# A change to a kernel

A Trainium2 kernel in Tile. Each change is traced through the code before it is run; then its result is given, and at the end why.

## The inputs

From the reference program:

~~~python
D_MODEL = 1024
BATCH = 1
SEQ = 128
DEPTH = 2
DEC_BATCH = 1
DEC_SEQ = 256
PAST_LEN = 128
GRID_W = 64
MIX_WIDTH = D_MODEL
A_WIDTH = MIX_WIDTH // 2
A_HEADS = 4
A_V_DIM = A_WIDTH // A_HEADS
A_QK_DIM = A_V_DIM // 2
B_WIDTH = MIX_WIDTH // 4
C_WIDTH = MIX_WIDTH - A_WIDTH - B_WIDTH
C_GROUPS = 4
C_GROUP_DIM = C_WIDTH // C_GROUPS
CHUNK = 128
CONV_W = 3
D_FF = 4 * D_MODEL
Q_BLOCK = 128
ROPE_BASE = 10000.0
ROPE_AXIS_DIM = A_QK_DIM // 2
IN_WIDTH = 3 * A_WIDTH + 3 * B_WIDTH + 2 * C_WIDTH
EPS = 1e-6
kernel_name = 'hybrid_diffattn_conv_chunkmlp_prefix_dit'
_drawn_inputs = setup_inputs
def setup_inputs(seed: int = 0) -> dict:
    key = jax.random.key(seed)
    ks = jax.random.split(key, 24)
    n = lambda k, s, sc: jax.random.normal(k, s, jnp.float32) * sc
    return {
        'x_prompt': n(ks[0], (BATCH, SEQ, D_MODEL), 1.0),
        'x_sample': n(ks[1], (DEC_BATCH, DEC_SEQ, D_MODEL), 1.0),
        'cache_k': n(ks[2], (DEC_BATCH, DEPTH, PAST_LEN, A_HEADS, 2 * A_QK_DIM), 1.0),
        'cache_v': n(ks[3], (DEC_BATCH, DEPTH, PAST_LEN, A_HEADS, A_V_DIM), 1.0),
        'c': n(ks[4], (DEC_BATCH, D_MODEL), 1.0),
        'c_ctx': n(ks[5], (D_MODEL,), 1.0),
        'w_mod': n(ks[6], (DEPTH, D_MODEL, 6 * D_MODEL), 0.5 * D_MODEL ** -0.5),
        'b_mod': n(ks[7], (DEPTH, 6 * D_MODEL), 0.02),
        'norm_mix': 1.0 + n(ks[8], (DEPTH, D_MODEL), 0.02),
        'norm_mlp': 1.0 + n(ks[9], (DEPTH, D_MODEL), 0.02),
        'w_in': n(ks[10], (DEPTH, D_MODEL, IN_WIDTH), D_MODEL ** -0.5),
        'lam_q1': n(ks[11], (DEPTH, A_QK_DIM), 0.1),
        'lam_k1': n(ks[12], (DEPTH, A_QK_DIM), 0.1),
        'lam_q2': n(ks[13], (DEPTH, A_QK_DIM), 0.1),
        'lam_k2': n(ks[14], (DEPTH, A_QK_DIM), 0.1),
        'subln': 1.0 + n(ks[15], (DEPTH, A_V_DIM), 0.02),
        'conv_w': n(ks[16], (DEPTH, CONV_W, B_WIDTH), CONV_W ** -0.5),
        'conv_b': n(ks[17], (DEPTH, B_WIDTH), 0.02),
        'w_s': n(ks[18], (DEPTH, C_GROUPS, CHUNK, CHUNK), CHUNK ** -0.5),
        'b_s': 1.0 + n(ks[19], (DEPTH, C_GROUPS, CHUNK), 0.02),
        'w_out': n(ks[20], (DEPTH, MIX_WIDTH, D_MODEL), MIX_WIDTH ** -0.5),
        'w_up': n(ks[21], (DEPTH, D_MODEL, D_FF), D_MODEL ** -0.5),
        'w_down': n(ks[22], (DEPTH, D_FF, D_MODEL), D_FF ** -0.5),
        'norm_final': 1.0 + n(ks[23], (D_MODEL,), 0.02),
    }
def setup_inputs(seed=0):
    import zlib
    import numpy as np
    out = dict(_drawn_inputs(seed))
    spreads = {}
    factors = {'norm_mix': 2.843,
     'norm_mlp': 4.576,
     'lam_q1': 6.32,
     'lam_k1': 6.1,
     'lam_q2': 7.442,
     'lam_k2': 8.0,
     'subln': 64.0,
     'conv_b': 24.869,
     'b_s': 25.344,
     'norm_final': 8.447,
     'cache_k': 8.0,
     'cache_v': 8.0}
    for name, (base, spread) in spreads.items():
        noise = np.random.default_rng([zlib.crc32(name.encode()), seed]).standard_normal(out[name].shape)
        drawn = base * np.exp(spread * noise) if base else spread * noise
        out[name] = __import__('jax').numpy.asarray(drawn.astype(out[name].dtype))
    for name, factor in factors.items():
        out[name] = (out[name] * factor).astype(out[name].dtype)
    return out
~~~

## The kernel

This version passes the check below. Parts that the changes do not touch are left out, as marked.

~~~python
import heapq
import math
from contextlib import ExitStack
import concourse.bass as bass
import concourse.tile as tile
from concourse import mybir
from concourse._compat import with_exitstack
F32 = mybir.dt.float32
F32R = mybir.dt.float32r
AF = mybir.ActivationFunctionType
ALU = mybir.AluOpType
AX = mybir.AxisListType
P = 128
DM = 1024
KT = DM // P
DEPTH = 2
TP = 128
TS = 256
T = TP + TS
NH = 4
GRID_W = 64
EPS = 1e-6
# ... lines 23 to 32 stand in the diff
    "later2": (4, 6),
    "spread": (2, 0),
    "final": (4, 3, 3, 3),
    "rstd": (3, 9),
# ... lines 37 to 48 left out
    "at12": (1, 1),
    "k0": (1, 1),
    "k1": (5, 5),
    "k2": (1, 3),
# ... lines 53 to 59 stand in the diff
    "cv0": (1, 3),
    "cv1": (2, 2),
# ... lines 62 to 77 stand in the diff
GROUPS = ((0, 0, TP), (1, TP, T))
S_BMOD, S_NMIX, S_NMLP, S_SUBLN, S_CW, S_CB = 0, 48, 56, 64, 65, 71
S_LAYER = 73
S_FINAL = DEPTH * S_LAYER
S_ALL = S_FINAL + KT
# ... lines 83 to 89 stand in the diff
    work = ctx.enter_context(tc.tile_pool(name="work", bufs=2))
    ps = ctx.enter_context(tc.tile_pool(name="ps", bufs=1, space=bass.MemoryType.PSUM))
# ... lines 92 to 101 stand in the diff
    bs = const.tile([P, DEPTH, 2, P], F32, name="bs")
    rp = const.tile([P, 2, TS], F32, name="rp")
    ones_d = const.tile([P, P], F32, name="ones_d")
    nc.vector.memset(ones_d, 1.0 / DM)
    sel = const.tile([P, 2], F32, name="sel")
    sh = const.tile([P, KT, 32], F32, name="sh")
# ... lines 108 to 112 left out
    nc.scalar.activation(se, c_sb, AF.Exp, scale=-1.0)
# ... lines 114 to 118 left out
    def start(gen, delay=0):
        clock[1] += 1
        heapq.heappush(queue, (clock[0] + delay, clock[1], gen))
    def step():
        _, _, gen = heapq.heappop(queue)
        wait = next(gen, None)
        if wait is not None:
            start(gen, wait)
    def go(gen):
        wait = next(gen, None)
        if wait is not None:
            start(gen, wait)
    def tick(n=1):
        for _ in range(n):
            clock[0] += 1
            while queue and queue[0][0] <= clock[0]:
                step()
# ... lines 136 to 139 left out
    def once(f, *args):
        f(*args)
        yield from ()
    def steps(gen, n, every):
        for i in range(n):
            next(gen, None)
            if i < n - 1:
                yield every
    ready = []
    state = {"chunk": 0}
    def raw_chunk(src):
        r = wpool.tile([P, 1024], F32, tag="raw", name="raw", bufs=6)
        nc.sync.dma_start(r, src)
        return r
    def refill(r=None):
        i = state["chunk"]
        if i == wall.shape[0]:
            return
        state["chunk"] = i + 1
        if r is None:
            r = raw_chunk(wall[i])
        hi = wpool.tile([P, 1024], F32R, tag="whi", name="whi", bufs=4)
        lo = wpool.tile([P, 1024], F32R, tag="wlo", name="wlo", bufs=4)
        ready.append((hi, lo))
        nc.scalar.copy(hi, r)
        yield 2
        nc.vector.tensor_sub(lo, r, hi.bitcast(F32))
    def chunk():
        return ready.pop(0)
    def acc_tile(name="acc"):
# ... lines 170 to 177 stand in the diff
        mm(out, wh[wsl], al[asl], start=False, stop=False)
        mm(out, wl[wsl], ah[asl], start=False, stop=last)
    modv = [const.tile([P, 6, KT, 2], F32, name=f"modv{d}") for d in range(DEPTH)]
    amix = [const.tile([P, KT, 2], F32, name=f"amix{d}") for d in range(DEPTH)]
    amlp = [const.tile([P, KT, 2], F32, name=f"amlp{d}") for d in range(DEPTH)]
    def mod_done(d, v, base, dts=slice(0, KT)):
# ... lines 184 to 187 left out
        if v in (1, 4):
            nc.vector.scalar_tensor_tensor(
# ... lines 190 to 193 left out
                ALU.add,
                ALU.mult,
            )
    def mod_products():
# ... lines 198 to 209 stand in the diff
                            mm(
                                pm[32 * j : 32 * j + 32, own],
                                sct[:, kt, :],
                                w[:, (4 * k + j) * width : (4 * k + j + 1) * width],
# ... lines 214 to 221 stand in the diff
    hh = const.tile([P, KT, TE], F32R, name="hh")
    hl = const.tile([P, KT, TE], F32R, name="hl")
    cb = const.tile([P, 2, DM], F32, name="cb")
    rows = const.tile([P, 256], F32R, name="rows")
    pick = const.tile([P, 4, 2], F32R, name="pick")
    def spread_silu():
        part = work.tile([P, 2, KT, 32], F32, name="part", tag="e")
# ... lines 229 to 239 left out
        for g in range(2):
            out = cb[:, g].rearrange("p (k j c) -> p j k c", k=KT, j=4)
            for j in (0, 2):
                pb = misc_tile("pb")
# ... lines 244 to 260 left out
    products = mod_products()
    sums = mod_sums()
    stat = {}
    def stat_tile(dt, eng=nc.gpsimd):
        sq = temp("sq")
        nc.scalar.activation(sq, x[:, dt, :], AF.Square)
        if dt == 0:
            stat["sq0"] = sq
        elif dt == 1:
            stat["acc"] = work.tile([P, T], F32, name="sacc", bufs=1)
            nc.vector.scalar_tensor_tensor(stat["acc"], stat["sq0"], 8.0 * EPS, sq, ALU.add, ALU.add)
        else:
            eng.tensor_add(stat["acc"], stat["acc"], sq)
    def rsqrt_refined(y, a, ms):
        nc.vector.tensor_mul(a, y, y)
        nc.vector.scalar_tensor_tensor(a, a, -0.5, ms, ALU.mult, ALU.mult)
        nc.vector.scalar_tensor_tensor(y, a, 1.5, y, ALU.add, ALU.mult)
# ... lines 278 to 284 stand in the diff
        yield 2
        a = work.tile([P, T], F32, name="rtmp", tag="rtmp", bufs=1)
        rsqrt_refined(y, a, pm[:, 0:T])
# ... lines 288 to 308 stand in the diff
    def scaled_high(dt, scale):
        for g, a, b in GROUPS:
            nc.scalar.activation(hh[:, dt, a:b], x[:, dt, a:b], AF.Identity, scale=scale[:, dt, g : g + 1])
    def scaled_low(dt, scale):
        for g, a, b in GROUPS:
            nc.vector.scalar_tensor_tensor(
                hl[:, dt, a:b], x[:, dt, a:b], scale[:, dt, g : g + 1], hh[:, dt, a:b].bitcast(F32),
                ALU.mult, ALU.subtract,
            )
    def shift_columns(shift):
        nc.scalar.copy(hh[:, :, T:TE], shift)
        nc.vector.tensor_sub(hl[:, :, T:TE], shift, hh[:, :, T:TE].bitcast(F32))
    def residual(dt, pacc, gate):
        for g, a, b in GROUPS:
            nc.vector.scalar_tensor_tensor(
                x[:, dt, a:b], pacc[:, a:b], gate[:, dt, g : g + 1], x[:, dt, a:b], ALU.mult, ALU.add
            )
# ... lines 326 to 333 stand in the diff
            yield 1
            scaled_low(dt, scale)
            stat_tile(dt)
        elif last:
            yield 1
            stat_tile(dt)
            final_scale(dt)
    def proj_tiles(a, n=1, cols=T, name="acc", order=tuple(range(KT)), later=0, make=acc_tile):
        w = [chunk() for _ in range(n)]
        pt = [make(name) for _ in range(n)]
        for i0, kt in enumerate(order):
            for i in range(n):
                mm3(pt[i][:, 0:cols], w[i], a, (slice(None), slice(kt * P, kt * P + P)),
                    (slice(None), kt, slice(0, cols)), i0 == 0, i0 == KT - 1)
                tick()
        for _ in range(n):
            start(refill(), later) if later else go(refill())
        return pt if n > 1 else pt[0]
    def proj_tokens(a, width):
# ... lines 353 to 355 left out
        per = 1024 // width
        for c in range(KT // per):
            wh, wl = chunk()
            for i in range(per):
                kt = c * per + i
                cols = slice(i * width, i * width + width)
                for tt in range(T // P):
                    ah = a[0][:, kt, tt * P : tt * P + P]
                    al = a[1][:, kt, tt * P : tt * P + P]
                    o = out[tt]
                    mm(o, ah, wh[:, cols], start=(kt == 0 and tt % n == 0), stop=False)
                    mm(o, ah, wl[:, cols], start=False, stop=False)
                    mm(o, al, wh[:, cols], start=False, stop=(kt == KT - 1 and (tt % n == n - 1 or tt == 2)))
                    if width == 512 or tt < 2:
# ... lines 370 to 396 stand in the diff
        li = 0.8 - 0.6 * math.exp(-0.3 * d)
        lv = work.tile([P, 4, 64], F32, name="lv", tag="e")
        nc.sync.dma_start(lv, lam[d])
        yield 2
        pr = work.tile([P, 2, 64], F32, name="lpr", bufs=1)
# ... lines 402 to 410 left out
    for d in range(DEPTH):
        lay = d * S_LAYER
        wt = {name: waits[d] for name, waits in WAIT.items() if len(waits) == DEPTH}
        a = (hh, hl)
        bias = work.tile([P, 2 * NPRE[d], 2], F32, name=f"bias{d}", bufs=1)
        def evict(i):
            h = i // 2
            if i % 2 == 0:
                for g, s0, s1, off in KSEG:
                    nc.vector.tensor_mul(k_t[:, h, off : off + s1 - s0], pre[i][:, s0:s1], stat["rstd"][:, s0:s1])
            else:
                nc.vector.scalar_tensor_tensor(
                    q_t[:, h], pre[i][:, 0:T], 0.125, stat["rstd"], ALU.mult, ALU.mult
                )
        def mixer_tiles():
            mix = wpool.tile([P, HALF * T], F32, tag="hidL", name="mix")
            return (
                mix[:, 0:1152].rearrange("p (h t) -> p h t", h=3),
                mix[:, 1152:2688].rearrange("p (h t) -> p h t", h=3),
                mix[:, 2688:4224].rearrange("p (n c) -> p n c", n=3),
                mix[:, 4224:4736],
# ... lines 432 to 529 stand in the diff
            nc.vector.tensor_sub(y[:, 1, i], yf, y[:, 0, i].bitcast(F32))
        LO, HI = slice(0, 64), slice(64, 128)
        parts = {}
        def rope_apply(t):
            rt = work.tile([P, 2, TS], F32, name="rt", tag="rope", bufs=1)
            s, t1 = rt[:, 0], rt[:, 1]
# ... lines 536 to 538 left out
            nc.gpsimd.tensor_add(t, t1, s)
        def keys(h):
            k = k_t[:, h % 3]
            nc.sync.dma_start(k[:, TP : 2 * TP], ck[d, h])
            nc.sync.dma_start(kT_out[d, h], k[:, 0:TP])
            yield wt["k0"]
# ... lines 545 to 558 stand in the diff
            rope_apply(q[:, TP:T])
            yield wt["q1"]
            qs = work.tile([P, 2, TS], F32R, name="qs")
            parts[h].append(qs)
            for c, own in enumerate((LO, HI)):
                nc.scalar.copy(qs[own, c], q[own, TP:T])
# ... lines 565 to 590 stand in the diff
                for g, s0, s1, off in KSEG:
# ... lines 592 to 598 stand in the diff
            nk = TP if u == 0 else T
# ... lines 600 to 612 stand in the diff
                nc.vector.tensor_reduce(nm[:, c : c + 1], sc[c][:, 0:nk], AX.X, ALU.max, negate=True)
            yield wt["at1"]
            e = work.tile([P, 2, T], F32, name="e", tag="e")
            s = work.tile([P, 2], F32, name="s")
# ... lines 617 to 627 left out
            pt = misc_tile("pt")
# ... lines 629 to 631 left out
            if u == 0:
                at_tiles[h] = (
                    work.tile([P, P], F32, name="atp"),
                    work.tile([P, 3, TS], F32, name="ats"),
# ... lines 636 to 644 left out
            cols = slice(h * P, h * P + P)
            po = acc_tile("po")
# ... lines 647 to 670 left out
            pt = acc_tile("pot")
# ... lines 672 to 680 left out
        def conv_input(ct, gc, px, cz):
            for s0, s1, off in ZSEG:
                nc.vector.tensor_mul(z[:, s0 + off : s1 + off], px[:, s0:s1], gc[:, s0:s1])
            yield wt["cv0"]
            w = lambda i: sm[:, lay + S_CW + 2 * i + ct : lay + S_CW + 2 * i + ct + 1]
            b = sm[:, lay + S_CB + ct : lay + S_CB + ct + 1]
            nc.scalar.activation(cz, z[:, 0 : T + 1], AF.Identity, bias=b, scale=w(0))
            yield wt["cv1"]
            for i in (1, 2):
                nc.vector.scalar_tensor_tensor(cz, z[:, i : T + 1 + i], w(i), cz, ALU.mult, ALU.add)
        def conv_output(ct, pb, cz):
            yf = temp("yf")
            for s0, s1, off in ZSEG:
# ... lines 694 to 708 stand in the diff
                g = 2 * ct + g2
                for i in range(3):
                    mm(pm[64 * g2 : 64 * g2 + 64, i * P : i * P + P], vsn[:, i, 64 * g : 64 * g + 64], wsT[:, g, :],
                       start=True, stop=True)
# ... lines 713 to 717 left out
        def chunk_mlp(ct):
            mx = work.tile([P, 3, P], F32, name="mx", tag="tB", bufs=2)
            start(chunk_mix(ct, mx), wt["mix"])
            pu = proj_tiles(a, name="pu")
            yf = temp("yf")
            nc.vector.tensor_mul(yf, pu[:, 0:T], mx.rearrange("p a b -> p (a b)"))
            start(split_y(NH + 2 + ct, yf), 1)
        if d == 0:
# ... lines 726 to 750 stand in the diff
        for i, pt in enumerate(nat):
            nc.scalar.copy(vsn[:, i, :], pt)
        for ct in range(2):
            chunk_mlp(ct)
        shift_columns(modv[d][:, 3])
        ya = (y[:, 0], y[:, 1])
        for i0 in range(0, KT, 2):
            outs = proj_tiles(ya, 2, T, "po2", (4, 5, 6, 0, 1, 2, 7, 3))
            for i in range(2):
                go(finish_x(i0 + i, outs[i], modv[d][:, 2], amlp[d]))
        if d == 1:
# ... lines 762 to 780 stand in the diff
                nc.vector.tensor_sub(al[:, i], r, ah[:, i].bitcast(F32))
            if f == 0:
                pts = proj_tiles(a, 2, TE, "pup")
                go(rstd_of_x())
                for i, pt in enumerate(pts):
                    go(hidden(i, pt, 5 + 2 * i))
            for i in range(2 - 2 * f, HALF):
                go(hidden(i, proj_tiles(a, 1, TE, "pup")))
            last = f == 1 and d + 1 == DEPTH
# ... lines 790 to 796 stand in the diff
                    mm3(pt[:, cols], w, (ah, al), (slice(None), slice(k * P, k * P + P)),
                        (slice(None), kt, cols), kt == 0, kt == HALF - 1)
                    tick()
            for dt in range(KT - 1 if last else KT):
                pt = acc_tile("pdn")
# ... lines 802 to 810 stand in the diff
        cols = slice(a, b)
        nc.vector.scalar_tensor_tensor(
            x[:, dt, cols], pt[:, cols], gate[:, dt, g : g + 1], x[:, dt, cols], ALU.mult, ALU.add
        )
        yield 1
        sq = temp("sq")
# ... lines 817 to 827 left out
        for k in range(0, KT, 2):
            eng = nc.gpsimd if k == 4 else nc.vector
# ... lines 830 to 835 left out
    for group in reversed(GROUPS):
        pt = acc_tile("pdn")
# ... lines 838 to 847 left out
def _pack(inp):
    import numpy as np
    A = {k: np.asarray(v) for k, v in inp.items()}
    xt = np.concatenate([A["x_prompt"][0], A["x_sample"][0]], 0).T
    out = {"xT": xt.reshape(KT, P, T).transpose(1, 0, 2)}
    out["cT"] = np.stack([A["c_ctx"], A["c"][0]], 1).reshape(KT, P, 2).transpose(1, 0, 2)
# ... lines 854 to 873 stand in the diff
            chunks.append(_tiles(w, U0 + ct * P))
        for i in range(KT):
            chunks.append(_tiles(A["w_out"][d], i * P))
        for f in range(2):
            for i in range(HALF):
                chunks.append(_tiles(A["w_up"][d], (f * HALF + i) * P))
# ... lines 880 to 887 left out
    small = np.zeros((P, S_ALL), np.float32)
    lam = np.stack([A[n] for n in ("lam_q1", "lam_k1", "lam_q2", "lam_k2")], 1)
# ... lines 890 to 909 left out
    out["rope"] = np.stack([np.tile(cs, (2, 1)), np.tile(sn, (2, 1))], 1).astype(np.float32)
    out["ident"] = np.eye(P, dtype=np.float32)
    return {k: np.ascontiguousarray(v) for k, v in out.items()}
def kernel(**inputs):
# ... lines 914 to 919 left out
    for name, a in packed.items():
        arrays[f"in_{name}_dram"] = a
        args.append(nc.dram_tensor(f"in_{name}_dram", a.shape, mybir.dt.from_np(a.dtype), kind="ExternalInput").ap())
    for i, (shape, dtype) in enumerate(_OUTS):
        args.append(nc.dram_tensor(f"out_{i}_dram", shape, mybir.dt.from_np(np.dtype(dtype)), kind="ExternalOutput").ap())
# ... lines 925 to 933 left out
~~~

## The check

Each version is built for the chip and then run in the instruction-level simulator with its race detector on. The run must end, and the outputs must be finite and agree with the reference within bounds. A version can fail by a data race, a semaphore race, a deadlock, NaN or inf, wrong values, a read of memory that it has not written, or a refusal by the build. The simulator fills memory that was never written with NaN and refuses most reads of bytes that still belong to an earlier tile. Tile gives a tile its slot at its first write; tiles of one tag take their slots in the order in which the code first writes them, while other ready work may be reordered; a deadlock over slots is found when the kernel is built. The race detector takes semaphore waits and drains, with what follows from them, as order. Queue order serves between TensorE's matmuls and transposes, except in the row-tile case below; on another engine it does not order a compute instruction's write after an earlier compute instruction's read, whatever the distance. It also counts as data races, when nothing orders them, two engines on one PSUM bank and 32-partition quadrant, reads included; two matmuls from different row tiles of one tiling mode into one bank and quadrant; and two Pool instructions in which different Q7 cores both read or both write the same 16 partitions, the cores being counted from each operand's start partition. A wait on an engine's compute instruction covers its earlier compute instructions. Most reads of SBUF or PSUM bytes last written under another tensor's name are refused, padding included.

## Change 1, to the kernel above

~~~diff
--- before.py
+++ after.py
@@ -23,10 +23,10 @@
 FT = 4 * DM // P
 HALF = FT // 2
 NPRE = (3, 3)
-PARTS = 4
+PARTS = (1, 1, 2, 4)
 WAIT = {
-    "sums_up": (8, 7),
-    "sums_down": (5, 0),
+    "sums_up": (6, 7),
+    "sums_down": (4, 0),
     "hid0": (1, 1),
     "hid1": (3, 3),
     "later": (4, 4),
@@ -53,7 +53,7 @@
     "q0": (1, 1),
     "q1": (5, 6),
     "q2": (1, 2),
-    "fh0": (14, 16),
+    "fh0": (16, 32),
     "fh1": (2, 5),
     "fh2": (2, 2),
     "fh3": (5, 5),
@@ -62,16 +62,16 @@
     "cv2": (2, 3),
     "cm0": (1, 1),
     "sy": (2, 2),
-    "normed": (3, 3),
-    "wait_normed": (1, 28),
+    "normed": (3, 2),
+    "wait_normed": (18, 50),
     "mix": (4, 4),
-    "heads": (4, 1),
-    "mods": (5, 0),
-    "mods0": (2, 0),
-    "sums": (7, 0),
-    "sums0": (58, 0),
-    "unit0": (24, 17),
-    "head": (24, 24),
+    "heads": (1, 4),
+    "mods": (8, 0),
+    "mods0": (14, 0),
+    "sums": (12, 0),
+    "sums0": (150, 0),
+    "unit0": (24, 24),
+    "head": (24, 23),
     "late": (0, 0),
     "unit": (8, 8),
 }
@@ -83,7 +83,7 @@
 Q0, K0, V0, GB0, GC0, XI0, U0, VS0 = 0, 512, 1024, 1536, 1792, 2048, 2304, 2560
 TE = T + 2
 @with_exitstack
-def dit_kernel(ctx, tc, xT, cT, wmod, wmodT, wall, ck, cv, ws, lam, bs_in, small, rope, ident_in, yT, kT_out, v_out):
+def dit_kernel(ctx, tc, xT, cT, wmod, wmodT, wall, wfirst, ck, cv, ws, lam, bs_in, small, rope, ident_in, yT, kT_out, v_out):
     nc = tc.nc
     const = ctx.enter_context(tc.tile_pool(name="const", bufs=1))
     wpool = ctx.enter_context(tc.tile_pool(name="wpool", bufs=1))
@@ -92,10 +92,10 @@
     ET = mybir.EngineType
     ctx.enter_context(tc.manual_schedule(engines={ET.PE, ET.Activation, ET.DVE, ET.Pool}))
     mm = nc.tensor.matmul
+    c_sb = const.tile([P, KT, 2], F32, name="c_sb")
+    nc.sync.dma_start(c_sb, cT)
     ahead = wpool.tile([P, 1024], F32, tag="raw", name="raw", bufs=6)
     nc.sync.dma_start(ahead, wmod[0, 0])
-    c_sb = const.tile([P, KT, 2], F32, name="c_sb")
-    nc.sync.dma_start(c_sb, cT)
     ident = const.tile([P, P], F32, name="ident")
     x = const.tile([P, KT, T], F32, name="x")
     sm = const.tile([P, S_ALL], F32, name="sm")
@@ -170,8 +170,8 @@
         return ps.tile([P, 512], F32, tag="acc", name=name, bufs=4)
     def misc_tile(name="misc"):
         return ps.tile([P, 512], F32, tag="misc", name=name, bufs=3)
-    def temp(name):
-        return work.tile([P, T], F32, name=name, tag="tA", bufs=4)
+    def temp(name, cols=T):
+        return work.tile([P, TE], F32, name=name, tag="tA", bufs=4)[:, 0:cols]
     def mm3(out, w, a, wsl, asl, first, last):
         (wh, wl), (ah, al) = w, a
         mm(out, wh[wsl], ah[asl], start=first, stop=False)
@@ -198,12 +198,13 @@
         for i, (d, v) in enumerate(MOD_PE):
             pm = ps.tile([P, 256], F32, tag="mod", name="pm", bufs=1)
             tr = work.tile([P, KT, 32], F32, name="tr", tag="rtmp", bufs=1)
-            n = per = PARTS if i == 0 else 1
-            width = 256 // n
-            for f in range(n):
-                own = slice(f * width, f * width + width)
-                for q in range(KT // per):
-                    w = ahead if (i, f, q) == (0, 0, 0) else raw_chunk(wmod[i, f * KT // per + q])
+            pieces = tuple((sum(PARTS[:f]), m) for f, m in enumerate(PARTS)) if i == 0 else ((0, KT),)
+            for t0, m in pieces:
+                own = slice(32 * t0, 32 * (t0 + m))
+                width = 32 * m
+                per = KT // m
+                for q in range(m):
+                    w = ahead if (i, t0, q) == (0, 0, 0) else raw_chunk(wmod[i, t0 + q])
                     for k in range(per):
                         kt = q * per + k
                         for j in range(4):
@@ -214,8 +215,11 @@
                                 start=(kt == 0),
                                 stop=(kt == KT - 1),
                             )
+                    if i > 0 and q % 2 == 1:
+                        yield
+                if i == 0:
                     yield
-                dts = slice(f * KT // n, (f + 1) * KT // n)
+                dts = slice(t0, t0 + m)
                 nc.vector.transpose(tr[:, dts].rearrange("p a b -> p (a b)"), pm[:, own])
                 mod_done(d, v, tr[:, :, 0:2], dts)
                 yield
@@ -278,7 +282,9 @@
     def rstd_of_x():
         pm = misc_tile("pstat")
         mm(pm[:, 0:T], ones_d, stat["acc"], start=True, stop=True)
-        y = stat["rstd"] = work.tile([P, T], F32, name="rstd", bufs=1)
+        stat["rstd1"] = work.tile([P, TE], F32, name="rstd", bufs=1)
+        nc.gpsimd.memset(stat["rstd1"][:, T:TE], 1.0)
+        y = stat["rstd"] = stat["rstd1"][:, 0:T]
         yield 2
         nc.scalar.activation(y, pm[:, 0:T], AF.Ln)
         nc.scalar.activation(y, y, AF.Exp, scale=-0.5)
@@ -288,21 +294,17 @@
     def normed(scale, shift, every):
         def times(dt):
             t = temp("t")
-            for g, a, b in GROUPS:
-                nc.vector.scalar_tensor_tensor(
-                    t[:, a:b], x[:, dt, a:b], scale[:, dt, g : g + 1], stat["rstd"][:, a:b], ALU.mult, ALU.mult
-                )
+            nc.vector.tensor_mul(t, x[:, dt], stat["rstd"])
             return t
         t = times(0)
         for dt in range(KT):
             for g, a, b in GROUPS:
-                nc.scalar.activation(hh[:, dt, a:b], t[:, a:b], AF.Identity, bias=shift[:, dt, g : g + 1])
+                nc.scalar.activation(
+                    t[:, a:b], t[:, a:b], AF.Identity, bias=shift[:, dt, g : g + 1], scale=scale[:, dt, g : g + 1]
+                )
+            nc.scalar.copy(hh[:, dt, 0:T], t)
             ahead = times(dt + 1) if dt + 1 < KT else None
-            for g, a, b in GROUPS:
-                nc.vector.scalar_tensor_tensor(
-                    hl[:, dt, a:b], t[:, a:b], shift[:, dt, g : g + 1], hh[:, dt, a:b].bitcast(F32),
-                    ALU.add, ALU.subtract,
-                )
+            nc.vector.tensor_sub(hl[:, dt, 0:T], t, hh[:, dt, 0:T].bitcast(F32))
             t = ahead
             if dt + 1 < KT:
                 yield every
@@ -326,8 +328,15 @@
     def final_scale(dt, cols=slice(0, T)):
         xs = x[:, dt, cols]
         nc.scalar.activation(xs, xs, AF.Identity, scale=sm[:, S_FINAL + dt : S_FINAL + dt + 1])
-    def finish_x(dt, pacc, gate, scale, last=False):
-        residual(dt, pacc, gate)
+    def finish_x(dt, pacc, gate, scale, last=False, gated=False):
+        if gated:
+            u = temp("u")
+            for g, a, b in GROUPS:
+                nc.scalar.activation(u[:, a:b], pacc[:, a:b], AF.Identity, scale=gate[:, dt, g : g + 1])
+            yield 1
+            nc.vector.tensor_add(x[:, dt], x[:, dt], u)
+        else:
+            residual(dt, pacc, gate)
         if scale is not None:
             yield 1
             scaled_high(dt, scale)
@@ -370,27 +379,35 @@
                         tick(1 if tt < 2 else 2)
             go(refill())
         return out
-    def shift_products(raws, bias, t0, t1):
-        n = t1 - t0
-        pb = misc_tile("psh")
-        for r in range(2):
-            for j in range(4):
-                kt = 4 * r + j
-                mm(pb[32 * j : 32 * j + 32, 0 : n * P], sh[:, kt, :], raws[:, t0:t1, kt * P : kt * P + P],
-                   start=(r == 0), stop=(r == 1))
+    def shift_products(raws, bias, ranges):
+        pbs = []
+        for t0, t1 in ranges:
+            pb = misc_tile("psh")
+            pbs.append(pb)
+            for r in range(2):
+                for j in range(4):
+                    kt = 4 * r + j
+                    mm(pb[32 * j : 32 * j + 32, 0 : (t1 - t0) * P], sh[:, kt, :], raws[:, kt, t0 * P : t1 * P],
+                       start=(r == 0), stop=(r == 1))
         yield 2
-        sb = work.tile([P, 512], F32, name="shb", tag="e")
-        nc.scalar.copy(sb[:, 0 : n * P], pb[:, 0 : n * P])
-        yield 2
+        sb = work.tile([P, 6 * P], F32, name="shb", tag="e")
+        for (t0, t1), pb in zip(ranges, pbs):
+            nc.scalar.copy(sb[:, t0 * P : t1 * P], pb[:, 0 : (t1 - t0) * P])
+        yield 3
         po = misc_tile("psb")
+        n = ranges[-1][1]
         for i in range(n):
             mm(po[:, 2 * i : 2 * i + 2], sb[:, i * P : i * P + P], sel, start=True, stop=True)
         yield 2
-        nc.vector.tensor_copy(bias[:, t0:t1], po[:, 0 : 2 * n].rearrange("p (i g) -> p i g", g=2))
+        nc.vector.tensor_copy(bias, po[:, 0 : 2 * n].rearrange("p (i g) -> p i g", g=2))
     z = const.tile([P, T + 3], F32, name="z")
     nc.gpsimd.memset(z, 0.0)
     ZSEG = ((0, TP, 1), (TP, T, 2))
     KSEG = ((0, 0, TP, 0), (1, TP, T, 2 * TP))
+    kl_t = [const.tile([P, 2, T], F32R, name=f"kl{i}") for i in range(2)]
+    qp_t = [const.tile([P, 2, TP], F32, name=f"qp{i}") for i in range(3)]
+    for t in (*kl_t, *qp_t):
+        nc.gpsimd.memset(t.bitcast(F32), 0.0)
     neg_lam = const.tile([P, DEPTH], F32, name="neg_lam")
     subg = const.tile([P, DEPTH], F32, name="subg")
     def lambdas(d):
@@ -432,98 +449,6 @@
                 mix[:, 4736:5248].rearrange("p (g t) -> p g t", g=NH),
                 mix[:, 5248:6016].rearrange("p (n c) -> p n c", n=3),
             )
-        if d == 0:
-            raws = wpool.tile([P, 2 * NPRE[d], 1024], F32, tag="hidH", name="raws")
-            w2 = [refill(raws[:, i]) for i in range(2 * NPRE[d])]
-            spread = spread_silu()
-            def load_raw(i):
-                nc.sync.dma_start(raws[:, i], wall[i])
-            def split(i):
-                next(w2[i])
-                next(w2[i], None)
-            def scaled(dt):
-                scaled_high(dt, amix[d])
-                scaled_low(dt, amix[d])
-            def load_x(dt):
-                nc.sync.dma_start(x[:, dt], xT[:, dt])
-            next(products)
-            nc.sync.dma_start(sm, small)
-            next(products)
-            load_raw(0)
-            load_x(0)
-            load_x(1)
-            for i in range(1, 4):
-                load_raw(i)
-            nc.sync.dma_start(ident, ident_in)
-            next(w2[0])
-            next(products)
-            next(w2[0], None)
-            for dt in range(2):
-                scaled(dt)
-            for i in range(1, 4):
-                split(i)
-            pre = [acc_tile("pkq") for _ in range(4)]
-            w4 = [chunk() for _ in range(4)]
-            def pre_step(j, kt):
-                mm3(pre[j][:, 0:T], w4[j], a, (slice(None), slice(kt * P, kt * P + P)),
-                    (slice(None), kt, slice(0, T)), kt == 0, kt == KT - 1)
-                tick()
-            for f in range(PARTS - 1):
-                for s in range(8):
-                    pre_step(s // 2, 2 * f + s % 2)
-                    if s in ((5, 6), (0, 2), (0, 1))[f]:
-                        next(products)
-                for dt in (2 * f + 2, 2 * f + 3):
-                    load_x(dt)
-                if f == PARTS - 2:
-                    for i in (4, 5):
-                        load_raw(i)
-                next(products)
-                for dt in (2 * f + 2, 2 * f + 3):
-                    scaled(dt)
-                for dt in (2 * f, 2 * f + 1):
-                    stat_tile(dt, eng=nc.vector)
-                if f == 0:
-                    next(spread)
-            for dt in (KT - 2, KT - 1):
-                stat_tile(dt, eng=nc.vector)
-            def shifted():
-                yield from steps(products, KT + 1, 2)
-                nc.vector.tensor_copy(sh[:, :, 0:2], modv[0][:, 0])
-                yield wt["wait_normed"]
-                yield from normed(amix[d], modv[d][:, 0], wt["normed"])
-            start(shifted(), 1)
-            start(steps(spread, 4, 3), wt["spread"])
-            start(rstd_of_x(), wt["rstd"])
-            q_t, k_t, v_t, cv_t, wsT, vsn = mixer_tiles()
-            for k in (4, 5):
-                start(w2[k], 4 * k - 14)
-            for i in range(4):
-                start(once(evict, i), 10 + i)
-            for j in range(4):
-                for kt in (KT - 2, KT - 1):
-                    pre_step(j, kt)
-            for _ in range(2):
-                start(refill(), wt["later2"])
-            for i in (4, 5):
-                pre.append(proj_tiles(a, 1, T, "pkq", later=wt["later"], make=misc_tile if i == 4 else acc_tile))
-                evict(i)
-        else:
-            q_t, k_t, v_t, cv_t, wsT, vsn = mixer_tiles()
-            start(rstd_of_x(), wt["rstd"])
-            pre = proj_tiles(a, 2, TE, "pkq")
-            def evict_all(i):
-                nc.vector.tensor_copy(bias[:, i], pre[i][:, T:TE])
-                evict(i)
-            for i in range(2):
-                start(once(evict_all, i), 1 + i)
-            def norm_part():
-                yield wt["wait_normed"]
-                yield from normed(amix[d], modv[d][:, 0], wt["normed"])
-            start(norm_part())
-            for i in range(2, 2 * NPRE[d]):
-                pre.append(proj_tiles(a, 1, TE, "pkq", later=wt["later"]))
-                evict_all(i)
         def split_y(i, yf):
             nc.scalar.copy(y[:, 0, i], yf)
             yield wt["sy"]
@@ -545,14 +470,14 @@
             rope_apply(k[:, 2 * TP :])
             yield wt["k1"]
             kh = work.tile([P, 2, T], F32R, name="kh")
-            kl = work.tile([P, T], F32R, name="kl")
+            kl = kl_t[h % 2]
             parts[h] = [kh, kl]
             for c, own in enumerate((LO, HI)):
                 nc.scalar.copy(kh[own, c], k[own, TP:])
             yield wt["k2"]
             for c, (own, other) in enumerate(((LO, HI), (HI, LO))):
                 nc.scalar.copy(kh[other, c], k[own, TP:])
-                nc.vector.tensor_sub(kl[own], k[own, TP:], kh[own, c].bitcast(F32))
+                nc.vector.tensor_sub(kl[own, c], k[own, TP:], kh[own, c].bitcast(F32))
         def queries(h):
             q = q_t[:, h % 3]
             yield wt["q0"]
@@ -565,26 +490,121 @@
             yield wt["q2"]
             for c, (own, other) in enumerate(((LO, HI), (HI, LO))):
                 nc.vector.tensor_sub(qs[other, c], q[own, TP:T], qs[own, c].bitcast(F32))
+        def first_head(h):
+            for g, s0, s1, off in KSEG:
+                kk = k_t[:, h, off : off + s1 - s0]
+                nc.scalar.activation(kk, kk, AF.Identity, bias=bias[:, 2 * h, g : g + 1])
+            go(keys(h))
+            yield wt["fh1"]
+            qb = bias[:, 2 * h + 1]
+            for c, own in enumerate((LO, HI)):
+                nc.scalar.activation(qp_t[h % 3][own, c], q_t[own, h, 0:TP], AF.Identity, bias=qb[own, 0:1])
+            nc.scalar.activation(q_t[:, h, TP:T], q_t[:, h, TP:T], AF.Identity, bias=qb[:, 1:2])
+            yield wt["fh2"]
+            go(queries(h))
+            yield wt["fh3"]
         def first_heads():
-            for h in range(NPRE[d]):
-                if h != 1:
-                    if d == 0:
-                        yield from shift_products(raws, bias, 2 * h, 2 * h + 4 - h)
-                    qb = bias[:, 2 * h + 1 : 2 * h + 4 - h : 2]
-                    nc.vector.tensor_scalar_mul(qb, qb, 0.125)
-                if h == 2:
-                    yield wt["fh0"]
-                for g, s0, s1, off in KSEG:
-                    kk = k_t[:, h, off : off + s1 - s0]
-                    nc.scalar.activation(kk, kk, AF.Identity, bias=bias[:, 2 * h, g : g + 1])
-                go(keys(h))
-                yield wt["fh1"]
-                for g, s0, s1, off in KSEG:
-                    qq = q_t[:, h, s0:s1]
-                    nc.scalar.activation(qq, qq, AF.Identity, bias=bias[:, 2 * h + 1, g : g + 1])
-                yield wt["fh2"]
-                go(queries(h))
-                yield wt["fh3"]
+            yield from shift_products(raws, bias, ((0, 4), (4, 6)))
+            qb = bias[:, 1::2]
+            nc.vector.tensor_scalar_mul(qb, qb, 0.125)
+            yield from first_head(0)
+            yield from first_head(1)
+            yield wt["fh0"]
+            yield from first_head(2)
+        if d == 0:
+            n = 2 * NPRE[d]
+            raws = wpool.tile([P, KT, n * P], F32, tag="hidH", name="raws")
+            pre = [(acc_tile if i < 4 else misc_tile)("pkq") for i in range(n)]
+            spread = spread_silu()
+            def load_x(dt):
+                nc.sync.dma_start(x[:, dt], xT[:, dt])
+            def split(kt):
+                nc.sync.dma_start(raws[:, kt], wfirst[kt])
+                hi = wpool.tile([P, 1024], F32R, tag="whi", name="whi", bufs=4)
+                lo = wpool.tile([P, 1024], F32R, tag="wlo", name="wlo", bufs=4)
+                pieces = (0, 3, 6) if kt == 0 else (0, 6)
+                for p0, p1 in zip(pieces, pieces[1:]):
+                    cols = slice(p0 * P, p1 * P)
+                    nc.scalar.copy(hi[:, cols], raws[:, kt, cols])
+                    nc.vector.tensor_sub(lo[:, cols], raws[:, kt, cols], hi[:, cols].bitcast(F32))
+                return hi, lo
+            def pre_step(i, kt, w):
+                mm3(pre[i][:, 0:T], w, a, (slice(None), slice(i * P, i * P + P)),
+                    (slice(None), kt, slice(0, T)), kt == 0, kt == KT - 1)
+                tick()
+            def warm(n):
+                for _ in range(n):
+                    mm(pre[0][:, 0:P], ones_d, ones_d, start=True, stop=True)
+            q_t, k_t, v_t, cv_t, wsT, vsn = mixer_tiles()
+            warm(8)
+            next(products)
+            nc.sync.dma_start(sm, small)
+            load_x(0)
+            warm(5)
+            next(products)
+            scaled_high(0, amix[d])
+            scaled_low(0, amix[d])
+            w = split(0)
+            for kt in range(KT):
+                ahead_w = None
+                for i in range(n):
+                    pre_step(i, kt, w)
+                    if kt == KT - 1:
+                        start(once(evict, i), 1)
+                    elif i == 0:
+                        if kt < 2:
+                            load_x(kt + 1)
+                        if kt in (0, 1, 3):
+                            next(products)
+                        ahead_w = split(kt + 1)
+                        if 0 < kt < KT - 2:
+                            load_x(kt + 2)
+                    elif i == 1:
+                        if kt in (0, 1, 3):
+                            next(products)
+                        scaled_high(kt + 1, amix[d])
+                        scaled_low(kt + 1, amix[d])
+                    elif i == 3:
+                        for dt in ((0,), (1, 2))[kt] if kt < 2 else (kt + 1,):
+                            stat_tile(dt, eng=nc.vector)
+                    if (kt, i) in ((5, 4), (6, 2), (6, 5), (7, 2)):
+                        next(products)
+                    if (kt, i) == (6, 4):
+                        start(rstd_of_x(), 1)
+                    if (kt, i) == (7, 4):
+                        next(products)
+                        nc.vector.tensor_copy(sh[:, :, 0:2], modv[0][:, 0])
+                        shift_columns(modv[0][:, 0])
+                        start(first_heads(), wt["heads"])
+                w = ahead_w
+            go(refill())
+            for i in range(3):
+                start(refill(), 3 + 3 * i)
+            nc.sync.dma_start(ident, ident_in)
+            start(steps(spread, 5, 3), wt["spread"])
+            start(normed(amix[d], modv[d][:, 0], wt["normed"]), wt["wait_normed"])
+        else:
+            q_t, k_t, v_t, cv_t, wsT, vsn = mixer_tiles()
+            start(rstd_of_x(), wt["rstd"])
+            pre = proj_tiles(a, 2, TE, "pkq")
+            def evict_all(i):
+                nc.vector.tensor_copy(bias[:, i], pre[i][:, T:TE])
+                if i % 2 == 1:
+                    nc.vector.tensor_scalar_mul(bias[:, i], bias[:, i], 0.125)
+                evict(i)
+            for i in range(2):
+                start(once(evict_all, i), 1 + i)
+            start(first_head(0), wt["heads"])
+            def norm_part():
+                yield wt["wait_normed"]
+                yield from normed(amix[d], modv[d][:, 0], wt["normed"])
+            start(norm_part())
+            for i in range(2, 2 * NPRE[d]):
+                pre.append(proj_tiles(a, 1, TE, "pkq", later=wt["later"]))
+                evict_all(i)
+                if i == 3:
+                    start(first_head(1), 1)
+            start(first_head(2), wt["fh0"])
         def later_heads():
             for h in range(NPRE[d], NH):
                 pk = proj_tiles(a, name="pk")
@@ -592,7 +612,9 @@
                     nc.scalar.copy(k_t[:, h % 3, off : off + s1 - s0], pk[:, s0:s1])
                 go(keys(h))
                 pq = proj_tiles(a, name="pq")
-                nc.scalar.mul(q_t[:, h % 3], pq[:, 0:T], 0.125)
+                for c, own in enumerate((LO, HI)):
+                    nc.scalar.mul(qp_t[h % 3][own, c], pq[own, 0:TP], 0.125)
+                nc.scalar.mul(q_t[:, h % 3, TP:T], pq[:, TP:T], 0.125)
                 go(queries(h))
         at_tiles = {}
         def attention(h, u):
@@ -600,13 +622,12 @@
             kh, kl, qs = parts[h]
             sc = [misc_tile("sc") for c in range(2)]
             for c in range(2):
-                r = slice(64 * c, 64 * c + 64)
                 if u == 0:
-                    mm(sc[c][:, 0:TP], q_t[r, h % 3, 0:TP], k_t[r, h % 3, 0:TP], start=True, stop=True)
+                    mm(sc[c][:, 0:TP], qp_t[h % 3][:, c], k_t[:, h % 3, 0:TP], start=True, stop=True)
                 else:
                     cols = slice((u - 1) * P, u * P)
                     mm(sc[c][:, 0:T], qs[:, c, cols], kh[:, c], start=True, stop=False)
-                    mm(sc[c][:, 0:T], qs[r, c, cols], kl[r], start=False, stop=True)
+                    mm(sc[c][:, 0:T], qs[:, c, cols], kl[:, c], start=False, stop=True)
             yield wt["at0"]
             nm = work.tile([P, 2], F32, name="nm")
             for c in range(2):
@@ -694,15 +715,37 @@
                 nc.vector.tensor_mul(yf[:, s0:s1], pb[:, s0:s1], cz[:, s0 + off - 1 : s1 + off - 1])
             yield wt["cv2"]
             yield from split_y(NH + ct, yf)
-        def conv(ct):
-            pg = proj_tiles(a, name="pgc")
-            gc = work.tile([P, T], F32, name="gc", tag="tB", bufs=2)
-            nc.scalar.copy(gc, pg[:, 0:T])
-            px = proj_tiles(a, name="pxi")
-            cz = work.tile([P, T + 1], F32, name="cz", tag="tB", bufs=2)
-            go(conv_input(ct, gc, px, cz))
-            pb = proj_tiles(a, name="pgb")
-            go(conv_output(ct, pb, cz))
+        def with_norm(t, pt):
+            nc.vector.tensor_mul(t, pt[:, 0:TE], stat["rstd1"])
+            for g, s0, s1 in GROUPS:
+                nc.scalar.activation(t[:, s0:s1], t[:, s0:s1], AF.Identity, bias=t[:, T + g : T + g + 1])
+        def after(gen, t, pt):
+            with_norm(t, pt)
+            yield 1
+            yield from gen
+        def conv(ct, pre=False):
+            cols = TE if pre else T
+            pg = proj_tiles(a, 1, cols, "pgc")
+            gc = work.tile([P, TE], F32, name="gc", tag="tB", bufs=2)
+            if pre:
+                with_norm(gc, pg)
+            else:
+                nc.scalar.copy(gc[:, 0:T], pg[:, 0:T])
+            px = proj_tiles(a, 1, cols, "pxi")
+            cz = work.tile([P, TE], F32, name="cz", tag="tB", bufs=2)[:, 0 : T + 1]
+            if pre:
+                xi = temp("xi", TE)
+                go(after(conv_input(ct, gc, xi, cz), xi, px))
+            else:
+                go(conv_input(ct, gc, px, cz))
+            pb = proj_tiles(a, 1, cols, "pgb")
+            if pre:
+                nonlocal y
+                y = wpool.tile([P, 2, KT, T], F32R, tag="hidH", name="y")
+                bf = temp("gb", TE)
+                go(after(conv_output(ct, bf, cz), bf, pb))
+            else:
+                go(conv_output(ct, pb, cz))
         def chunk_mix(ct, mx):
             pm = misc_tile("pmix")
             for g2 in range(2):
@@ -726,25 +769,24 @@
             nc.sync.dma_start(rp, rope)
         nc.sync.dma_start(cv_t, cv[d])
         nc.sync.dma_start(wsT, ws[d])
-        start(first_heads(), wt["heads"])
         if d == 0:
             nc.sync.dma_start(bs, bs_in)
             for i in range(DEPTH):
                 start(lambdas(i), 4 + 4 * i)
-            start(steps(products, 3 * KT + 3, wt["mods"]), wt["mods0"])
-            start(steps(sums, 2 * KT, wt["sums"]), wt["sums0"])
+            start(steps(products, 3 * (KT // 2 + 1), wt["mods"]), wt["mods0"])
+            start(steps(sums, 4, wt["sums"]), wt["sums0"])
         def units(h):
             for u in range(3):
                 go(attention(h, u))
                 yield wt["unit"]
         for h in range(NH):
             start(units(h), wt["unit0"] + wt["head"] * h + (wt["late"] if h > 1 else 0))
+        y = None
+        conv(0, True)
         nat = proj_tokens(a, 512)
         for i, pt in enumerate(nat):
             nc.scalar.copy(v_t[:, i, :], pt)
         nc.sync.dma_start(v_out[d], v_t[:, 0, :])
-        y = wpool.tile([P, 2, KT, T], F32R, tag="hidH", name="y")
-        conv(0)
         later_heads()
         conv(1)
         nat = proj_tokens(a, 256)
@@ -762,19 +804,18 @@
             start(steps(sums, 2 * KT, wt["sums_up"]), 2)
         for f in range(2):
             if d == 0:
-                start(steps(sums, 16, wt["sums_up"]), 2)
+                start(steps(sums, 20, wt["sums_up"]), 2)
             ah = wpool.tile([P, HALF, T], F32R, tag="hidH", name="ah")
             al = wpool.tile([P, HALF, T], F32R, tag="hidL", name="al")
             def hidden(i, pt, wait=0):
                 if wait:
                     yield wait
-                r = temp("relu")
-                ub = work.tile([P, 2], F32, name="ub")
-                nc.vector.tensor_copy(ub, pt[:, T:TE])
-                nc.vector.tensor_mul(r, pt[:, 0:T], stat["rstd"])
+                r = temp("relu", TE)
+                nc.vector.tensor_mul(r, pt[:, 0:TE], stat["rstd1"])
                 yield wt["hid0"]
                 for g, s0, s1 in GROUPS:
-                    nc.scalar.activation(r[:, s0:s1], r[:, s0:s1], AF.Relu, bias=ub[:, g : g + 1])
+                    nc.scalar.activation(r[:, s0:s1], r[:, s0:s1], AF.Relu, bias=r[:, T + g : T + g + 1])
+                r = r[:, 0:T]
                 nc.scalar.activation(r, r, AF.Square)
                 nc.scalar.copy(ah[:, i], r)
                 yield wt["hid1"]
@@ -790,7 +831,7 @@
             if f == 1 and not last:
                 shift_columns(modv[d + 1][:, 0])
             if d == 0:
-                start(steps(sums, 24, wt["sums_down"]), 2)
+                start(steps(sums, 30 - 8 * f, wt["sums_down"] + f), 2)
             def down(pt, w, c, cols):
                 for k in range(8):
                     kt = c * 8 + k
@@ -802,9 +843,9 @@
                 for c in range(2):
                     down(pt, chunk(), c, slice(0, T))
                     go(refill())
-                go(finish_x(dt, pt, modv[d][:, 5], amix[d + 1] if f == 1 and not last else None, last))
+                go(finish_x(dt, pt, modv[d][:, 5], amix[d + 1] if f == 1 and not last else None, last, True))
     gate = modv[DEPTH - 1][:, 5]
-    y = work.tile([P, T], F32, name="rstd", bufs=1)
+    y = work.tile([P, TE], F32, name="rstd", bufs=1)[:, 0:T]
     newton = work.tile([P, T], F32, name="rtmp", tag="rtmp", bufs=1)
     def finish_part(dt, group, pt):
         g, a, b = group
@@ -854,20 +895,29 @@
     wm = A["w_mod"].reshape(DEPTH, KT, P, 6, KT, 4, 32)
     mods = [wm[d, :, :, v].transpose(0, 1, 3, 2, 4).reshape(KT, P, 1024) for d, v in MOD_PE]
     d, v = MOD_PE[0]
-    first = wm[d, :, :, v].reshape(KT // PARTS, PARTS, P, PARTS, KT // PARTS, 4, 32).transpose(3, 0, 2, 1, 5, 4, 6)
-    mods[0] = first.reshape(KT, P, 1024)
+    first = []
+    for f, m in enumerate(PARTS):
+        t0 = sum(PARTS[:f])
+        part = wm[d, :, :, v, t0 : t0 + m].reshape(m, KT // m, P, m, 4, 32).transpose(0, 2, 1, 4, 3, 5)
+        first.append(part.reshape(m, P, 1024))
+    mods[0] = np.concatenate(first)
     out["wmod"] = np.stack(mods)
     wm = A["w_mod"].reshape(DEPTH, DM, 6, KT, P)
     out["wmodT"] = np.stack([wm[d, :, v].transpose(1, 2, 0) for d, v in MOD_DVE])
     chunks = []
+    out["wall"] = None
     for d in range(DEPTH):
         w = A["w_in"][d]
         kq = [_tiles(w, base + h * P) for h in range(NH) for base in (K0, Q0)]
         wv = w[:, V0 : V0 + 512].reshape(4, 2, P, 512).transpose(0, 2, 1, 3)
         convs = [[_tiles(w, base + ct * P) for base in (GC0, XI0, GB0)] for ct in range(2)]
         n = 2 * NPRE[d]
-        chunks += kq[:n] + list(wv.reshape(4, P, 1024))
-        chunks += convs[0] + kq[n:] + convs[1]
+        wv = list(wv.reshape(4, P, 1024))
+        if d == 0:
+            out["wfirst"] = np.stack(kq[:n]).reshape(n, P, KT, P).transpose(2, 1, 0, 3).reshape(KT, P, n * P)
+        else:
+            chunks += kq[:n]
+        chunks += convs[0] + wv + kq[n:] + convs[1]
         wv = w[:, VS0 : VS0 + 256].reshape(2, 4, P, 256).transpose(0, 2, 1, 3)
         chunks += list(wv.reshape(2, P, 1024))
         for ct in range(2):
~~~

### Trace

1. Hunks in order.
- `PARTS = (1, 1, 2, 4)` and new delays: trace order.
- `wfirst` argument; `c_sb` load moved first.
- `temp` widened to TE = 386.
- `mod_products`: pieces of unequal width in `pm`, new yields.
- `rstd_of_x`: tile `rstd1` of TE columns, Pool memset of two columns.
- `normed`, gated `finish_x`: arithmetic moved to ScalarE.
- `shift_products`: two `psh` tiles and `psb` (tag misc), `sb` of 768 columns (tag e).
- New const tiles `kl_t`, `qp_t` with Pool memsets.
- Prologue rewritten: `raws` [P, 8, 768] (hidH), `pre` as 4 acc + 2 misc, `split`, `warm`.
- Attention matmuls over 128 rows.
- `conv(0, True)` with `with_norm`; `y` created inside it.
- `sums` step counts, `hidden` bias from `r`, `_pack` order.

2. `products` count. For i = 0 each piece yields twice (products, then transpose with `mod_done`): 8 yields. The prologue calls `next(products)` twice before the loop and twice at each of kt 0, 1, 3: 8 calls. Pieces cover dt 0; 1; 2–3; 4–7. `scaled_high(kt + 1, ...)` needs dt 1 at (0,1), dt 2 at (1,1), dt 4 at (3,1); each follows its piece's second `next`. For i = 1: four yields at odd q plus one, 5 in all, matching (5,4), (6,2), (6,5), (7,2), (7,4). The copy from `modv[0][:, 0]` follows the fifth. The remaining three vectors take `3 * (KT // 2 + 1)` = 15. The counts agree.

3. `pm` bank and packing. Piece widths are 32, 32, 64, 128; each chunk holds per × 4 × width = 1024 columns in all four cases. In `_pack`, the transpose gives (q, p, k, j, dt, c), matching column `(4 * k + j) * width`. Each piece's group closes with `stop=(kt == KT - 1)` before the next `start`, which clears bits only, so earlier pieces' data stands.

4. Loads and statistics. `load_x`: 0 before the loop, 1 at kt 0, 2 and 3 at kt 1, then 4..7 at kt 2..5. `stat_tile`: 0 at kt 0; 1, 2 at kt 1; 3..7 at kt 2..6. Each x tile is loaded earlier than its first read. `rstd_of_x` starts at (6,4), after dt 7 at (6,3). `sq0` is held across two `temp` uses at most, within 4 slots.

5. Is `rstd` complete before `evict(0)`? With c the clock after the tick of (6,4), the matmul is traced at c+1, Ln/Exp at c+3, the refinement at c+5. (7,0) ticks to c+2, and `start(once(evict, 0), 1)` runs at c+3. The rstd generator was re-queued at c+1, earlier in `clock[1]` than the evict, so Ln/Exp are traced first. But `evict(0)` (c+3) and `evict(1)` (queued at c+3, run at c+4) come before `rsqrt_refined` at c+5. They read the unrefined estimate `exp(-0.5 ln ms)`, written by ScalarE under the same name. This is finite; with exp off by up to 165 ULP (the Trainium skill, ScalarE: Activation LUTs) the error is near 2e-5 on head 0's k and q. The refinement's later write to `y` on VectorE follows a VectorE read, an edge Tile tracks.

6. misc slots (`bufs=3`). First writes in order: `pre[4]`, `pre[5]` at kt 0, `pstat` at c+1. Three live. `pstat` frees at c+5; `evict(4)` is traced at c+7, `evict(5)` at c+8. `first_heads` starts at c+6 plus `"heads"` 1: at c+7, after `evict(4)`, which was queued first. At that point the first `psh` takes `pstat`'s slot and the second takes `pre[4]`'s. On TensorE, c+7 is the tick after the (7,5) matmuls; `evict(4)` needs only (7,4). VectorE work ahead of `evict(4)` includes the `sh` copy and `shift_columns`' sub, which needs its ScalarE copy.

7. `shift_columns(modv[0][:, 0])` writes `hh[:, :, T:TE]`, while `pre_step` reads columns 0:T; no overlap. `psb` at c+12 takes a slot freed by `evict(5)` or the `sb` copies. `spread` now starts after the loop; its `pb` tiles each have own readers. No cycle shows here.

8. whi/wlo (`bufs=4`). `split` makes 8 pairs, each freed after its six `pre_step`s. `split(kt + 1)` needs the slot of kt−3, long finished on TensorE. Four refills follow at c+7, c+10, c+13, c+16. `proj_tiles("pgc")` pops at c+7; the first refill's `lo` is written after `yield 2`, at c+9. The first `mm3` is traced at c+7 with no tick before it: `go(refill())` runs to `yield 2`, having appended `(hi, lo)` and, of their writes, traced only `nc.scalar.copy(hi, r)`.

9. Following step 8. After `go(refill())` the code makes only `start` calls and DMAs, with no tick, until `conv(0, True)`. There `proj_tiles` does `w = [chunk() ...]`, and `ready` holds exactly that one pair, since `split` never appends. The first `mm3` traces three matmuls before its `tick()`; the third is `mm(out, wl[wsl], ah[asl], ...)`, reading `wl[:, 0:128]`. `nc.vector.tensor_sub(lo, r, hi.bitcast(F32))` is queued for clock c+9. So kt 0 (clock c+7) and kt 1 (clock c+8) read `lo` columns 0:256 before any write to that tile is traced. From kt 2 on the write precedes. Only DMAs and `start` calls are printed between the two points; `mixer_tiles` and the function definitions do not tick. The clock is as counted.

10. What the read meets. `lo` has no writer before those two matmuls in trace order, so no read-after-write wait exists; the later `tensor_sub` is instead ordered after them. The slot, if given at the first write, holds bytes of an earlier `split` pair (`wlo` of kt 4). The simulator refuses most reads of bytes that still belong to an earlier tile. How the builder treats a tile read before its first write is not printed; the Trainium skill does not say.

11. Remaining places. `kl_t`: quadrants `[other, c]` stay zero from the memset, so the 128-row product equals the old 64-row one; the memset goes through an F32 view of an F32R tile, a possible refusal. `qp_t` likewise. `normed` at c+7+18 overwrites `hh` while conv(0) reads it until c+31: pgb's kt 2 is traced at c+25, and `normed` writes dt 0 at c+25, dt k at c+25+3k, behind pgb's reads; but `proj_tokens` from c+31 needs normed tiles, with 4 ticks per kt against 3, starting with dt 2 done, which holds. `y` takes hidH after `raws`' last reader at c+7. The unused-writer `y = None` is rebound before `split_y`. SBUF growth: about 9 KiB const; the total cannot be formed from the printed lines.

12. Weighing. The read of `wlo` before its write at pgc kt 0 and 1 is fixed by trace order and so comes on every schedule; it is met first, as a read of another tile's bytes. A build refusal (space, or the unslotted read) is possible but unseen. The unrefined `rstd` in steps 5 is small and later. The forecast is failure by a read of unwritten or stale memory.

Verdict before the run: it reads memory that it has not written, or goes out of bounds (chance of passing: 7 in 100).

### Result

The version read memory that it had not written, or went out of bounds.

~~~text
RuntimeError: Attempt to read data for sbuf tensor wlo_639 (id: 86) accessed memory that's potentially conflicting with
  - wlo_406 (line 524, id: 62)
~~~

## Trying a fix

Step 9 already found this: `wlo_639` is the `lo` tile of the lone `go(refill())`, read by pgc's third matmul while its `tensor_sub` waits two ticks. `wlo_406` fits step 10's earlier `split` tile in that slot. The first pair must be fully written in trace order before `conv(0, True)` pops it.

~~~diff
--- before.py
+++ after.py
@@ -578,5 +578,6 @@
                         start(first_heads(), wt["heads"])
                 w = ahead_w
-            go(refill())
+            for _ in refill():
+                pass
             for i in range(3):
                 start(refill(), 3 + 3 * i)
~~~

Running the generator to its end traces the copy and the subtraction before pgc. The next refills start 3 and 6 ticks later and are popped after 8 and 16, so their `lo` is written first. The pair uses the slots of kt 4, whose matmuls are traced earlier, so no cycle appears. The remaining risks are the unrefined `rstd` of step 5, whose error should be small, and a fault in the later part that the first one hid. Chance of passing: 80 in 100.

The patched version passed the check.

The run confirms that tracing the first pair whole removes the refusal and that no second fault lay behind it in the simulator; the patched version was not run on a chip. The patch cures the fault. It gives up the `yield 2` gap of this one pair, whose subtraction now stands on VectorE ahead of `evict(5)`. Moving the `tensor_sub` ahead of `yield 2` inside `refill` should also mend it, at the cost of that gap for every pair.

## Why change 1 failed

The check refuses most reads of bytes that still belong to an earlier tile. `refill` and `proj_tiles` also stand in the original kernel. There the prologue traced `lo` of the first four pairs by `next` before `w4` popped them, and `start(w2[k], 4 * k - 14)` put the other two four and eight ticks ahead of their pops. A chip would be harmed too: by the code, two matmuls add stale low parts into `pgc` (not run).

The trace in hindsight. Step 9 decided it.

Step 6 holds: "at c+7, after `evict(4)`, which was queued first". At (7,4), `start(once(evict, i), 1)` gives c+7, and `first_heads` also c+7, queued later. Step 8's refill times c+7, c+10, c+13, c+16 also hold.

Step 10's "`wlo` of kt 4" rests on slots being reused in turn; the message shows a `wlo` tile but not its kt. The passing run settles the builder doubts: space and the F32-view memsets were accepted, and the failing run shows that the build also let the unwritten read through. The unrefined `rstd` read by `evict(0)` and `evict(1)` remains in the patched version, within bounds. Steps 7 and 9 leaned partly on left-out lines.

To carry over. When a change moves the calls of a generator that publishes a tile before its last write (`ready.append` ahead of `yield 2`), count the ticks between that call and the first pop, and check that every write is traced before the first read.
